# A change to a kernel

A Trainium2 kernel in Tile. Each change is traced through the code before it is run; then its result is given, and at the end why.

## The inputs

From the reference program:

~~~python
D_MODEL = 1024
BATCH = 1
SEQ = 512
DEPTH = 1
N_MEM = 256
GM_GROUPS = 4
GM_DIM = 128
GM_CHUNK = 128
GM_WIDTH = GM_GROUPS * GM_DIM
DN_HEADS = 4
DN_DK = 128
DN_DV = 128
DN_CHUNK = 64
CONV_W = 4
DN_QK = DN_HEADS * DN_DK
DN_V = DN_HEADS * DN_DV
MIX_WIDTH = GM_WIDTH + DN_V
D_FF = 4 * D_MODEL
XA_HEADS = 4
XA_DIM = D_MODEL // XA_HEADS
EPS = 1e-6
IN_SIZES = (GM_WIDTH, GM_WIDTH, DN_QK, DN_QK, DN_V, DN_V, DN_HEADS, DN_HEADS)
D_IN = 2 * GM_WIDTH + 2 * DN_QK + 2 * DN_V + 2 * DN_HEADS
PLE_DIM = 256
ML_HEADS = 4
ML_DQK = 128
ML_DV = 256
ML_CONV = 4
ML_CHUNK = 64
SW_Q_HEADS = 16
SW_KV_HEADS = 4
SW_HEAD_DIM = 64
SW_WINDOW = 128
D_FF_2 = 4 * D_MODEL
ML_QK_W = ML_HEADS * ML_DQK
ML_V_W = ML_HEADS * ML_DV
SW_Q_W = SW_Q_HEADS * SW_HEAD_DIM
SW_KV_W = SW_KV_HEADS * SW_HEAD_DIM
SPLIT_SIZES = (2 * ML_QK_W, ML_V_W, ML_V_W, 2 * ML_HEADS, SW_Q_W, SW_KV_W, SW_KV_W, D_MODEL, D_MODEL)
N_IN = sum(SPLIT_SIZES)
_drawn_inputs = setup_inputs
def setup_inputs(seed=0):
    out = dict(first_inputs(seed))
    for name, value in second_inputs(seed + 1).items():
        if name != "x":
            out[name + "_2"] = value
    return out
def setup_inputs(seed=0):
    import zlib
    import numpy as np
    out = dict(_drawn_inputs(seed))
    spreads = {}
    factors = {'norm_mix': 2.988,
     'gm_ln_g': 8.0,
     'gm_ln_b': 8.0,
     'gm_bs': 6.104,
     'dn_onorm': 6.638,
     'norm_xa': 8.0,
     'norm_mem': 8.0,
     'norm_ffn': 10.263,
     'mlstm_norm_g_2': 4.117,
     'sinks_2': 8.0,
     'norm_ple_g_2': 27.26}
    for name, (base, spread) in spreads.items():
        noise = np.random.default_rng([zlib.crc32(name.encode()), seed]).standard_normal(out[name].shape)
        drawn = base * np.exp(spread * noise) if base else spread * noise
        out[name] = __import__('jax').numpy.asarray(drawn.astype(out[name].dtype))
    for name, factor in factors.items():
        out[name] = (out[name] * factor).astype(out[name].dtype)
    return out
~~~

## The kernel

This version passes the check below. Parts that the changes do not touch are left out, as marked.

~~~python
import math
from contextlib import ExitStack
import numpy as np
import concourse.bass as bass
import concourse.tile as tile
from concourse import mybir
F32 = mybir.dt.float32
F32R = mybir.dt.float32r
I32 = mybir.dt.int32
AF = mybir.ActivationFunctionType
ALU = mybir.AluOpType
AX = mybir.AxisListType
DRAM = bass.MemoryType.DRAM
PSUM = bass.MemoryType.PSUM
P = 128
KT = 8
T = 512
NB = 4
# ... lines 19 to 26 left out
C_ONORM = C_CONV2 + 32
NVEC = C_ONORM + 1
# ... lines 29 to 35 left out
MASKS = ["ident", "upper", "slower", "bd16", "bd32", "m16", "m32", "prev", "cur"]
BMASKS = ["ident16", "half"]
def masks():
    r = np.arange(P)[:, None]
    c = np.arange(P)[None, :]
    m = {"ident": r == c, "upper": r <= c, "slower": r > c}
# ... lines 42 to 51 left out
class Kern:
    def __init__(self, tc, ctx, D, out, dbg=None):
        self.tc, self.nc, self.ctx, self.D, self.out = tc, tc.nc, ctx, D, out
        self.dbg = dbg or {}
        self.const = ctx.enter_context(tc.tile_pool(name="const", bufs=1))
        self.wp = ctx.enter_context(tc.tile_pool(name="wp", bufs=3))
        self.wx, self.wn = None, 0
        self.perm = list(range(13))
        self.dp = ctx.enter_context(tc.tile_pool(name="dr", bufs=1, space=DRAM))
# ... lines 61 to 67 stand in the diff
        self.ps = ctx.enter_context(tc.tile_pool(name="ps", bufs=1, space=PSUM))
        self.n = 0
    def uid(self, s):
        self.n += 1
        return f"{s}_{self.n}"
# ... lines 73 to 75 left out
    def slot(self, i, shape, dt=F32):
# ... lines 77 to 82 left out
    def psc(self, tag, bufs=None):
        return self.pc.tile([P, T], F32, tag=tag, name=self.uid(tag), bufs=bufs)
    def psums(self):
        return self.tc.tile_pool(name=self.uid("pc"), bufs=2, space=PSUM)
    def pss(self):
        return self.ps.tile([P, T], F32, tag="s", name=self.uid("pss"))
# ... lines 89 to 91 left out
    def mask(self, n):
        return self.masks[:, MASKS.index(n), :]
    def maskb(self, n, b=4):
        i = MASKS.index(n)
        return self.masks[:, i:i + 1, :].broadcast_to([P, b, P])
# ... lines 97 to 99 left out
    def vcol(self, name, k):
        c = VCOL[name] + k
        return self.vec[:, c:c + 1]
    def row(self, name, w):
        return self.rows[:, RCOL[name]:RCOL[name] + w]
    def setup(self):
        nc, D = self.nc, self.D
        self.x = self.const.tile([P, KT, T], F32, name="x_fm")
        self.vec = self.const.tile([P, NVEC], F32, name="vec")
        self.ones = self.const.tile([P, P], F32, name="ones")
        nc.vector.memset(self.ones, 1.0)
        ps = self.pss()
        for _ in range(9):
            nc.tensor.matmul(ps[:, :P], self.ones, self.ones, start=True, stop=True)
        nc.scalar.dma_start(self.vec, D["vec"])
        one = self.t(self.tp, [P, 1], "one", bufs=1)
        nc.gpsimd.memset(one, 1.0)
        nc.scalar.activation(one, one, AF.Copy)
        self.load_x(0, 1)
        self.wu = []
        for i in range(4):
            src = D["w_in_u"][i // 2][:, 2 * (i % 2):2 * (i % 2) + 2]
            nxt = lambda a: lambda: self.load_x(a, min(a + 1, KT))
            self.wu.append(self.wload(src, 2, T, [(slice(0, 1), nxt(2 * i + 1)), (slice(1, 2), nxt(2 * i + 2))]))
# ... lines 124 to 129 left out
        nc.sync.dma_start(self.rows, D["rows"].broadcast_to([P, NROW]))
        for c in (VCOL["mlstm_norm_g_2"],):
            nc.vector.tensor_scalar(out=self.vec[:, c:c + 8], in0=self.vec[:, c:c + 8], scalar1=0.5, scalar2=None, op0=ALU.mult)
        c0, c1 = C_CONV1, C_CONV2 + 32
        nc.vector.tensor_scalar(out=self.vec[:, c0:c1], in0=self.vec[:, c0:c1], scalar1=0.5, scalar2=None, op0=ALU.mult)
# ... lines 135 to 137 left out
    def rsqrt(self, pool, v, n, tag):
# ... lines 139 to 144 left out
        for _ in range(3):
# ... lines 146 to 165 left out
        nc.vector.scalar_tensor_tensor(out=a, in0=a, scalar=2.0, in1=s, op0=ALU.mult, op1=ALU.add)
        return a
    def sum_jobs(self, name):
        nc, n = self.nc, 16
        W, S = self.D[name], self.sums[name]
        full = S[0].shape[1] == 4
        def copy(o, i):
            self.tc.keep_in_program_order(nc.scalar.dma_start(o, i))
        def add(o, i):
            self.tc.keep_in_program_order(nc.gpsimd.dma_start(o, i, accum_op=ALU.add))
        def step(i):
            if i < n:
                a, s = W[i], S[i]
                copy(s[:, 1::2], a[:, 0:s.shape[1] // 2])
                for j in range(0, s.shape[1], 2):
                    copy(s[:, j:j + 1], a[:, 2:3])
            if 0 <= i - 1 < n:
                a, s = W[i - 1], S[i - 1]
                add(s[:, 0:1], a[:, 3:4])
                if full:
                    add(s[:, 2:3], a[:, 0:1])
            if 0 <= i - 2 < n:
                s = S[i - 2]
                add(s[:, 1:2], s[:, 0:1])
            if full and 0 <= i - 3 < n:
                s = S[i - 3]
                add(s[:, 3:4], s[:, 1:2])
        self.jobs += [(lambda i=i: step(i)) for i in range(n + 2 + full)]
    def job(self):
        self.calls += 1
        if self.jobs and self.calls % self.every == 0:
# ... lines 197 to 205 left out
    def wload(self, src, kt, n, pieces=None):
        nc = self.nc
        raw, hi, lo = self.wtiles(kt, n)
        for c, then in pieces or [(slice(0, kt), None)]:
            nc.sync.dma_start(raw[:, c], src[:, c])
            if then:
                then()
            nc.scalar.copy(hi[:, c], raw[:, c])
            nc.vector.tensor_tensor(out=lo[:, c], in0=raw[:, c], in1=hi[:, c].bitcast(F32), op=ALU.subtract)
        return hi, lo
    def wgran(self, name, g, n=256, nk=8, pieces=None):
        if self.wx is None:
            self.job()
        src = self.D[name]
        parts = []
        for h in range(nk // 4):
            parts.append(self.wload(src[g, h], 4, n, pieces if h == 0 else None))
        hi = [parts[k // 4][0][:, k % 4] for k in range(nk)]
        lo = [parts[k // 4][1][:, k % 4] for k in range(nk)]
        return hi, lo
    def mm3(self, ps, ah, al, bh, bl, first, last, more=False):
# ... lines 227 to 233 stand in the diff
        for j, o in enumerate(tiles):
            ps = self.psd()
            c = slice(j * P, (j + 1) * P)
            for k in range(nk):
                self.mm3(ps[:, :ncol], wh[k][:, c], wl[k][:, c], xh[k], xl[k], k == 0, k == nk - 1)
            evac(o, ps[:, :ncol])
    def proj_tm(self, w, xh, xl, n, evac, ntt=NB):
        wh, wl = w
# ... lines 242 to 248 left out
    def split_sb(self, hi, lo, src, scale=None):
        nc = self.nc
        if scale is None:
            nc.scalar.copy(hi, src)
            nc.vector.tensor_tensor(out=lo, in0=src, in1=hi.bitcast(F32), op=ALU.subtract)
        else:
            nc.scalar.activation(hi, src, AF.Copy, scale=scale)
            nc.vector.scalar_tensor_tensor(out=lo, in0=src, scalar=scale, in1=hi.bitcast(F32), op0=ALU.mult, op1=ALU.subtract)
    def sq_acc(self, acc, src, k, scale=None, n=T):
        nc = self.nc
        kw = {} if scale is None else {"scale": scale}
        if k == 0:
            nc.scalar.activation(acc, src, AF.Square, **kw)
# ... lines 262 to 269 stand in the diff
        for b in range(ntt):
            nc.tensor.matmul(ps[:, b:b + 1], acc[:, b * P:(b + 1) * P], self.ones[:, 0:1], start=True, stop=True)
        v = self.t(self.tp, [P, ntt], tag + "v")
        nc.vector.tensor_scalar(out=v, in0=ps[:, :ntt], scalar1=1.0 / 1024, scalar2=eps, op0=ALU.mult, op1=ALU.add)
        return self.rsqrt(self.tp, v, ntt, tag)
    def tok_bc(self, rs, tag, ntt=NB, out=None):
        nc = self.nc
        rb = self.t(self.tp, [P, ntt, P], "e1")
        nc.vector.tensor_copy(rb, rs.rearrange("p (b o) -> p b o", o=1).broadcast_to([P, ntt, P]))
        ps = self.pss()
        for b in range(ntt):
            nc.tensor.transpose(ps[:, b * P:(b + 1) * P], rb[:, b], self.mask("ident"))
        bc = self.t(self.tp, [P, ntt * P], "bc", bufs=1) if out is None else out
        nc.scalar.copy(bc, ps[:, :ntt * P])
        return bc
    def norm_tile(self, k, xh, xl, acc, gname):
        self.split_sb(xh[k], xl[k], self.x[:, k], self.vcol(gname, k))
        self.sq_acc(acc, self.x[:, k], k)
    def new_acc(self):
        return self.t(self.tp, [P, T], "acc", bufs=1)
    def conv_silu(self, ps, rs_bc, col, out):
# ... lines 291 to 294 left out
        w = lambda j: self.vec[:, col + j:col + j + 1]
        nc.scalar.activation(c, xr, AF.Copy, scale=w(3))
# ... lines 297 to 299 left out
        th = self.t(self.tp, [P, T], "sq")
        nc.scalar.activation(th, c, AF.Tanh)
        nc.vector.scalar_tensor_tensor(out=out, in0=th, scalar=1.0, in1=c, op0=ALU.add, op1=ALU.mult)
    def mixer(self):
        nc, tc, D = self.nc, self.tc, self.D
        xh, xl = self.pair((0, 1)), self.pair((2, 3))
        acc = self.new_acc()
        for k in range(KT):
            self.norm_tile(k, xh, xl, acc, "norm_mix")
        with tc.tile_pool(name="mx", bufs=2) as mp, self.psums() as self.pc:
            self.mp = mp
            pss = [self.psc(f"c{i // 2}") for i in range(4)]
            for k in range(KT):
                wh, wl = (w[:, k % 2] for w in self.wu[k // 2])
                for o, ps in enumerate(pss):
                    c = slice(o * P, (o + 1) * P)
                    self.mm3(ps, wh[:, c], wl[:, c], xh[k], xl[k], k == 0, k == KT - 1)
# ... lines 317 to 323 stand in the diff
        gw = self.slot(8, [P, 4, T])
        wsT = gw[:, 3].rearrange("p (g t) -> p g t", g=4)
        gr = gw[:, 0:3]
        vs = self.slot(7, [P, NB, 4, P])
        vl = [vs[:, c] for c in range(NB)]
        def ev_u(o, ps):
            xr = self.t(self.tp, [P, T], "e1")
            nc.vector.tensor_tensor(out=xr, in0=ps, in1=bc, op=ALU.mult)
            nc.scalar.activation(gu[:, o], xr, AF.Gelu_apprx_tanh)
        def ev_v(g2):
            ag, ve = self.t(mp, [P, 8, 2], "gt"), self.t(mp, [P, 8], "ge")
            def f(tt, ps):
                v = vl[tt][:, 2 * g2:2 * g2 + 2]
                nc.scalar.activation(v.rearrange("p a b -> p (a b)"), ps, AF.Gelu_apprx_tanh, scale=rs[:, tt:tt + 1])
                st = self.t(mp, [P, 2, 6], "gs", bufs=1)
                for i in range(2):
                    nc.vector.bn_stats(out=st[:, i], in_=v[:, i])
                    nc.vector.bn_aggr(out=ag[:, 2 * tt + i], in_=st[:, i])
                if tt < NB - 1:
                    return
                nc.vector.tensor_scalar(out=ve, in0=ag[:, :, 1], scalar1=EPS, scalar2=None, op0=ALU.add)
                r = self.rsqrt(mp, ve, 8, "gr")
                for j in range(8):
                    d = vl[j // 2][:, 2 * g2 + j % 2]
                    nc.vector.tensor_scalar(out=d, in0=d, scalar1=ag[:, j, 0:1], scalar2=r[:, j:j + 1], op0=ALU.subtract, op1=ALU.mult)
                c = slice(g2 * 256, g2 * 256 + 256)
                for t in range(NB):
                    d2 = vl[t].rearrange("p a b -> p (a b)")[:, c]
                    nc.gpsimd.tensor_tensor(out=d2, in0=d2, in1=gr[:, 0, c], op=ALU.mult)
                    nc.gpsimd.tensor_tensor(out=d2, in0=d2, in1=gr[:, 1, c], op=ALU.add)
            return f
        for o, ps in enumerate(pss):
# ... lines 356 to 358 left out
        nc.gpsimd.tensor_tensor(out=wsT, in0=wsT, in1=self.maskb("upper"), op=ALU.mult)
        nc.sync.dma_start(gr, self.D["gm_rows"].broadcast_to([P, 3, T]))
        self.proj_tm(wv[0], xh, xl, 256, ev_v(0))
        self.proj_tm(self.wgran("w_in_gv", 1), xh, xl, 256, ev_v(1))
        def mix():
            ya_h, ya_l = self.slot(5, [P, 4, T], F32R), self.slot(6, [P, 4, T], F32R)
            for c in range(NB):
                ps = self.psc(f"c{c % 2}")
                for g in range(4):
                    nc.tensor.matmul(ps[:, g * P:(g + 1) * P], vl[c][:, g], wsT[:, g], start=True, stop=True)
                m = self.t(self.tp, [P, 4, P], "e1")
                cs = slice(c * P, (c + 1) * P)
                nc.vector.tensor_tensor(out=m, in0=ps.rearrange("p (g t) -> p g t", g=4), in1=gr[:, 2].rearrange("p (g t) -> p g t", g=4), op=ALU.add)
                nc.vector.tensor_tensor(out=m, in0=m, in1=gu[:, :, cs], op=ALU.mult)
                self.split_sb(ya_h[:, :, cs], ya_l[:, :, cs], m)
            self.ya = ([ya_h[:, k] for k in range(4)], [ya_l[:, k] for k in range(4)])
        return mix
    def add_res(self, o, ps):
        self.nc.vector.tensor_tensor(out=self.x[:, o], in0=ps, in1=self.x[:, o], op=ALU.add)
    def deltanet(self, xh, xl, rs, bc, mix):
        nc, mp = self.nc, self.mp
        ba = self.t(mp, [P, NB, 8], "ba", bufs=1)
        def ev_gate(c0, n):
            def f(tt, ps):
                r = rs[:, tt:tt + 1]
                if c0 + n > T:
                    nc.vector.tensor_scalar(out=ba[:, tt], in0=ps[:, T - c0:n], scalar1=r, scalar2=None, op0=ALU.mult)
                m = min(n, T - c0)
                g = self.t(self.tp, [P, 260], "e1")[:, :m]
                th = self.t(self.tp, [P, 260], "sq")[:, :m]
                nc.vector.tensor_scalar(out=g, in0=ps[:, :m], scalar1=r, scalar2=0.5, op0=ALU.mult, op1=ALU.mult)
# ... lines 390 to 396 stand in the diff
                         lambda o, ps: self.conv_silu(ps, bc, C_CONV1 + 4 * (4 * o + h), qk[h][o]))
        def do_v(h):
            for o in range(2):
                v[h + o] = self.t(mp, [P, T], "dv")
            self.proj_fm(self.wgran("w_in_v", h // 2), xh, xl, (0, 1),
                         lambda o, ps: self.conv_silu(ps, bc, C_CONV1 + 4 * (8 + h + o), v[h + o]))
        def do_gate(g):
            self.proj_tm(self.wgran("w_in_gate", g, 260), xh, xl, 260, ev_gate(260 * g, 260))
# ... lines 405 to 411 stand in the diff
        mix()
        do_v(0)
        pr = self.dn_prep(ba)
        do_gate(0)
        yb_h, yb_l = self.slot(4, [P, 4, T], F32R), self.slot(8, [P, 4, T], F32R)
        do_head(0)
        do_qk(1)
        do_head(1)
        do_qk(2)
        do_v(2)
# ... lines 422 to 432 stand in the diff
        beta, z = m("beta"), m("dz")
        nc.scalar.activation(beta, ba[:, :, 0:4], AF.Tanh, scale=0.5)
        nc.vector.tensor_scalar(out=beta, in0=beta, scalar1=1.0, scalar2=0.5, op0=ALU.add, op1=ALU.mult)
        bias = lambda n: self.row(n, 4).rearrange("p (o h) -> p o h", o=1).broadcast_to([P, NB, 4])
# ... lines 437 to 441 left out
        nc.vector.scalar_tensor_tensor(out=g, in0=sp.rearrange("p (b h) -> p b h", h=4), scalar=-1.0,
                                       in1=ea.rearrange("p (o h) -> p o h", o=1).broadcast_to([P, NB, 4]), op0=ALU.mult, op1=ALU.mult)
        g2 = g.rearrange("p b h -> p (b h)")
        ps = self.psc("c0")
        nc.tensor.matmul(ps[:, 0:16], self.mask("upper"), g2, start=True, stop=True)
# ... lines 447 to 455 left out
    def dn_head(self, h, q, k, v, pr, gate, yb_h, yb_l):
        nc, mp = self.nc, self.mp
        V, TT = nc.vector, nc.vector.tensor_tensor
        blk = lambda ap, b: ap[:, b * P:(b + 1) * P]
        col = lambda ap: ap.rearrange("p (b o) -> p b o", o=1).broadcast_to([P, NB, P])
        b4 = lambda tag, bufs=2: self.t(mp, [P, NB, P], tag, bufs=bufs)
        v4 = lambda ps: ps.rearrange("p (b t) -> p b t", b=NB)
        ident = self.mask("ident")
        e = str(h % 2)
        psc = lambda: self.psc("c" + e)
        def transp(src):
            ps = psc()
            for b in range(NB):
                nc.tensor.transpose(blk(ps, b), blk(src, b), ident)
            return ps
        def mm4(lhs, rhs):
            ps = psc()
            for b in range(NB):
                nc.tensor.matmul(blk(ps, b), lhs(b), rhs(b), start=True, stop=True)
# ... lines 475 to 477 left out
        for b in range(NB):
            nc.scalar.activation(blk(psq, b), blk(psq, b), AF.Square, accum_out=ss[:, 0, b:b + 1])
        psk = transp(k)
        for b in range(NB):
            nc.scalar.activation(blk(psq, b), blk(psk, b), AF.Square, accum_out=ss[:, 1, b:b + 1])
        s2 = ss.rearrange("p a b -> p (a b)")
        V.tensor_scalar(out=s2, in0=s2, scalar1=EPS, scalar2=None, op0=ALU.add)
        r = self.rsqrt(mp, s2, 8, "dr")
        s1 = self.t(mp, [P, NB], "ds1", bufs=1)
        TT(out=s1, in0=r[:, 4:8], in1=r[:, 4:8], op=ALU.mult)
        TT(out=s1, in0=s1, in1=pr["beta"][:, :, h], op=ALU.mult)
        kd = self.t(mp, [P, NB], "dkd", bufs=1)
        TT(out=kd, in0=s1, in1=pr["wl"][:, :, h], op=ALU.mult)
        ri = self.t(mp, [P, NB], "dvi", bufs=1)
# ... lines 492 to 506 stand in the diff
        psQ = mm4(lambda b: blk(k, b), lambda b: blk(q, b))
# ... lines 508 to 514 stand in the diff
        split = lambda ap, c: ap.rearrange("p b (o c) -> p b o c", c=c)
        def mmp(lhs, rhs, n):
            ps = psc()
            for b in range(NB):
# ... lines 519 to 525 stand in the diff
        Lp, Rp = b32("dVb")[:, :, :16], b32("dY")[:, :, :16]
        nc.scalar.copy(Lp, psL)
# ... lines 528 to 535 stand in the diff
            n, m = 15 - j, j + 1
            nc.vector.tensor_tensor(out=Ob[:, :n, :m], in0=Lb[:, m:, j:m].broadcast_to([32, n, m]),
               in1=Tb[:, j:m, :m].broadcast_to([32, n, m]), op=ALU.mult)
            nc.vector.tensor_tensor(out=Tb[:, m:, :m], in0=Tb[:, m:, :m], in1=Ob[:, :n, :m], op=ALU.subtract)
        for b in range(NB):
            nc.sync.dma_start(Rp[:, b], Tb[8 * b:8 * b + 8])
        T_ = b32("dTb")
        TT(out=split(T_, 16), in0=split(Rp, 16).broadcast_to([P, NB, 2, 16]),
           in1=split(self.bmask("half"), 16).broadcast_to([P, NB, 2, 16]), op=ALU.mult)
        Md = masked(Md, "m16")
        masked(Mo, "m32")
        for lv, Mx in ((16, Md), (32, Mo)):
            psY = mmp(Mx, lambda b: T_[:, b], 32)
            Vb = b32("dVb")
            V.transpose(flat(Vb), flat(T_))
            nc.vector.tensor_tensor(out=split(Vt, 32), in0=split(Vb, 32).broadcast_to([P, NB, 4, 32]),
               in1=split(self.maskb("bd32"), 32), op=ALU.mult)
            Y = b32("dY")
            nc.scalar.copy(Y, psY)
# ... lines 555 to 558 left out
        nc.scalar.activation(Zs, Z, AF.Copy, scale=-1.0)
        V.transpose(flat(Zt), flat(Zs))
        for i in (0, 64):
            nc.scalar.copy(Vt[i:i + 32, :, i + 32:i + 64], Zt[i + 32:i + 64])
        Tt = Md
        ps = psc()
        for b in range(NB):
            nc.tensor.transpose(ps[0:64, b * P:b * P + 64], Vt[0:64, b, 0:64], ident[0:64, 0:64])
        nc.scalar.copy(Tt[0:64, :, 0:64], v4(ps)[0:64, :, 0:64])
        psA = psc()
        for b in range(NB):
            nc.tensor.matmul(psA[64:128, b * P:b * P + 64], M[0:64, b, 64:128], Tt[0:64, b, 0:64], start=True, stop=True)
        A = b4("dA" + e, 1)
        nc.scalar.copy(A[64:128, :, 0:64], v4(psA)[64:128, :, 0:64])
        psV = psc()
        for b in range(NB):
            nc.tensor.matmul(psV[0:64, b * P:b * P + 64], A[64:128, b, 0:64], Vt[64:128, b, 64:128], start=True, stop=True)
        TT(out=Vt[0:64, :, 64:128], in0=Vt[0:64, :, 64:128], in1=v4(psV)[0:64, :, 0:64], op=ALU.subtract)
        psu = mm4(lambda b: Vt[:, b], lambda b: vt[:, b])
        up, wT = vt, ked
        nc.scalar.copy(up, v4(psu))
        psw = mm4(lambda b: ked[:, b], lambda b: Vt[:, b])
        nc.scalar.copy(wT, v4(psw))
        o = b4("do", 1)
        S = None
        for b in range(NB):
            if b == 0:
                vn = up[:, 0]
            else:
                ps1 = psc()
# ... lines 589 to 592 left out
            if b < NB - 1:
                ps2 = psc()
                nc.tensor.matmul(ps2[:, :P], kdec[:, b], vn, start=True, stop=True)
                S = self.t(mp, [P, P], "dS" + e)
                if b == 0:
                    V.tensor_copy(S, ps2[:, :P])
                else:
                    V.scalar_tensor_tensor(out=S, in0=S0, scalar=pr["edl"][:, b, h:h + 1], in1=ps2[:, :P], op0=ALU.mult, op1=ALU.add)
            ps3 = psc()
            nc.tensor.matmul(ps3[:, :P], QKT[:, b], vn, start=True, stop=True)
            if b == 0:
                nc.scalar.copy(o[:, 0], ps3[:, :P])
            else:
                nc.tensor.matmul(ps3[:, P:2 * P], blk(q, b), S0, start=True, stop=True)
                nc.scalar.activation(o[:, b], ps3[:, P:2 * P], AF.Copy, scale=ed[:, b])
# ... lines 608 to 611 left out
            nc.scalar.activation(junk[:, b], o[:, b], AF.Square, accum_out=so[:, b:b + 1])
        sc = self.t(mp, [P, NB], "dsc")
        V.tensor_scalar(out=sc, in0=r[:, 0:4], scalar1=P ** -0.5, scalar2=None, op0=ALU.mult)
        TT(out=so, in0=so, in1=sc, op=ALU.mult)
        TT(out=so, in0=so, in1=sc, op=ALU.mult)
# ... lines 617 to 628 stand in the diff
        def ev(o, ps):
            self.add_res(o, ps)
            self.norm_tile(o, xh, xl, acc, "norm_xa")
        for g in range(4):
# ... lines 633 to 639 stand in the diff
        acc = self.t(self.tp, [P, M], "acc", bufs=1)
        for k in range(KT):
            raw = self.t(self.tp, [P, M], "e1")
            nc.sync.dma_start(raw, self.D["mem"][:, k])
            self.split_sb(mh[:, k], ml[:, k], raw, self.vcol("norm_mem", k))
            self.sq_acc(acc, raw, k, n=M)
        rs = self.tok_rs(acc, "rsm", 2)
        bc = self.tok_bc(rs, "bcm", 2)
        ah, al = [mh[:, k] for k in range(KT)], [ml[:, k] for k in range(KT)]
        kh, kl = self.slot(2, [P, KT, M], F32R), self.slot(3, [P, KT, M], F32R)
        def ev_k(o, ps):
            t = self.t(self.tp, [P, M], "e1")
            nc.vector.tensor_tensor(out=t, in0=ps, in1=bc, op=ALU.mult)
# ... lines 653 to 658 stand in the diff
                c = slice(256 * g, 256 * g + 256)
                self.split_sb(vh[:, tt, c], vl[:, tt, c], ps, rs[:, tt:tt + 1])
# ... lines 661 to 666 stand in the diff
        kh, kl, vh, vl = mem
        rs = self.tok_rs(acc, "rs")
        ident = self.mask("ident")
        oh, ol = [], []
        with self.tc.tile_pool(name="xa", bufs=2) as xp, self.psums() as self.pc:
            sc, nsc = self.t(xp, [P, NB], "sc", bufs=1), self.t(xp, [P, NB], "nsc", bufs=1)
            nc.vector.tensor_scalar(out=sc, in0=rs, scalar1=1.0 / 16, scalar2=None, op0=ALU.mult)
            nc.vector.tensor_scalar(out=nsc, in0=sc, scalar1=-1.0, scalar2=None, op0=ALU.mult)
            qs = []
            for h in range(4):
                q = self.slot((0, 1, 7, 4)[h], [P, 4, T], F32R)
                def ev_q(o, ps, q=q):
                    self.split_sb(q[:, o], q[:, 2 + o], ps)
                self.proj_fm(self.wgran("xa_wq", h), xh, xl, (0, 1), ev_q)
                qs.append(q)
                pT = self.t(xp, [P, 4, T], "pT", F32R)
                for t2 in range(2):
                    ps = self.psc("sc").rearrange("p (i m) -> p i m", i=2)
                    for i in range(2):
                        c = slice((2 * t2 + i) * P, (2 * t2 + i + 1) * P)
                        for k in range(2):
                            self.mm3(ps[:, i], q[:, k, c], q[:, 2 + k, c], kh[:, 2 * h + k], kl[:, 2 * h + k], k == 0, k == 1)
# ... lines 689 to 693 left out
                    for i in range(2):
                        nc.scalar.activation(p[:, i], ps[:, i], AF.Exp, bias=mx[:, i:i + 1], scale=sc[:, 2 * t2 + i:2 * t2 + i + 1], accum_out=sm[:, i:i + 1])
# ... lines 696 to 698 left out
                    pt = self.psc("pt", 1).rearrange("p (m i t) -> p m i t", m=2, i=2)
                    for m in range(2):
                        for i in range(2):
                            nc.tensor.transpose(pt[:, m, i], p[:, i, m * P:(m + 1) * P], ident)
                    c = slice(256 * t2, 256 * t2 + 256)
                    pv = pt.rearrange("p m i t -> p m (i t)")
                    self.split_sb(pT[:, 0:2, c], pT[:, 2:4, c], pv)
                for o in range(2):
                    ps = self.psc("po", 1)
                    f = slice((2 * h + o) * P, (2 * h + o + 1) * P)
                    for m in range(2):
                        self.mm3(ps, vh[:, m, f], vl[:, m, f], pT[:, m], pT[:, 2 + m], m == 0, m == 1)
                    if o == 0:
                        O = self.slot((0, 1, 7, 4)[h], [P, 4, T], F32R)
                    self.split_sb(O[:, o], O[:, 2 + o], ps)
                    oh.append(O[:, o])
                    ol.append(O[:, 2 + o])
        xh, xl = self.pair((2, 3)), self.pair((5, 6))
        acc = self.new_acc()
        def ev(o, ps):
            self.add_res(o, ps)
            self.norm_tile(o, xh, xl, acc, "norm_ffn")
# ... lines 721 to 723 left out
        return xh, xl, acc
    def st_operand(self, slots):
        t = [self.slot(i, [P, 2, 4, 256], F32R) for i in slots]
        hi = [t[6][:, 0], t[4][:, 0], t[4][:, 1], t[0][:, 0], t[0][:, 1], t[2][:, 0], t[2][:, 1]]
        lo = [t[6][:, 1], t[5][:, 0], t[5][:, 1], t[1][:, 0], t[1][:, 1], t[3][:, 0], t[3][:, 1]]
        return t, hi, lo
    def st_fill(self, H, k, e1, e2):
        nc = self.nc
        TT, STT = nc.vector.tensor_tensor, nc.vector.scalar_tensor_tensor
# ... lines 733 to 735 left out
        TT(out=ms[:, 3], in0=e2[:, h[1]], in1=e1[:, h[1]], op=ALU.subtract)
        TT(out=ms[:, 1], in0=e1[:, h[0]], in1=e1[:, h[1]], op=ALU.subtract)
        STT(out=ms[:, 2], in0=ms[:, 3], scalar=-1.0, in1=e1[:, h[0]], op0=ALU.mult, op1=ALU.subtract)
        STT(out=ms[:, 0], in0=ms[:, 2], scalar=-1.0, in1=e2[:, h[0]], op0=ALU.mult, op1=ALU.subtract)
        self.split_sb(t[6][:, 0, k], t[6][:, 1, k], e1[:, h[0]])
        self.split_sb(t[4][:, :, k], t[5][:, :, k], e2.rearrange("p (a c) -> p a c", a=2))
        self.split_sb(t[2][:, :, k], t[3][:, :, k], ms[:, 2:4])
        self.split_sb(t[0][:, :, k], t[1][:, :, k], ms[:, 0:2])
    def st_weights(self, name, g):
# ... lines 745 to 747 left out
        def part(srcs, n=2, first=0):
            raw, hi, lo = self.wtiles(2, T)
# ... lines 750 to 770 left out
    def st_gemm(self, name, g, H, o1, post):
        nc = self.nc
        TT = nc.vector.tensor_tensor
        w = self.st_weights(name, g)
        _, hi, lo = H
# ... lines 776 to 778 left out
        def prod(i, ps, m, first):
            ah, al = w[i]
# ... lines 781 to 783 left out
        def add(n, t, ps, op=ALU.add):
# ... lines 785 to 801 left out
    def ffn(self, w1, w2, xh, xl, acc, slots, post):
        nc = self.nc
        with self.tc.tile_pool(name=self.uid("px"), bufs=4, space=PSUM) as self.px:
            bc = None
            for q in range(4):
                H = None
                for g in range(4):
# ... lines 809 to 811 left out
                    if bc is None:
                        bc = self.tok_bc(self.tok_rs(acc, "rs"), "bc")
# ... lines 814 to 818 left out
                    H = H or self.st_operand(slots)
# ... lines 820 to 822 left out
    def between(self):
        nc = self.nc
        g12 = self.t(self.tp, [P, KT], "g12", bufs=1)
        c1, c2 = VCOL["norm_final"], VCOL["norm_mix_g_2"]
        nc.vector.tensor_tensor(out=g12, in0=self.vec[:, c1:c1 + 8], in1=self.vec[:, c2:c2 + 8], op=ALU.mult)
        ops = None
        def ev(o):
# ... lines 830 to 832 left out
            xh, xl, acc, acc2 = ops
# ... lines 834 to 836 left out
        def fin():
            self.dump("x3", self.x)
            xh, xl, acc, acc2 = ops
            r1 = self.tok_rs(acc, "rs")
            ps = self.pss()
            for b in range(NB):
                nc.tensor.matmul(ps[:, b:b + 1], acc2[:, b * P:(b + 1) * P], self.ones[:, 0:1], start=True, stop=True)
            v = self.t(self.tp, [P, NB], "rs2v")
            nc.vector.tensor_tensor(out=v, in0=ps[:, :NB], in1=r1, op=ALU.mult)
            nc.vector.tensor_tensor(out=v, in0=v, in1=r1, op=ALU.mult)
            nc.vector.tensor_scalar(out=v, in0=v, scalar1=1.0 / 1024, scalar2=EPS, op0=ALU.mult, op1=ALU.add)
            r2 = self.rsqrt(self.tp, v, NB, "rs2")
            nc.vector.tensor_tensor(out=r2, in0=r2, in1=r1, op=ALU.mult)
            bc = self.tok_bc(r2, "bc")
            b1 = self.tok_bc(r1, "bc", out=self.slot(8, [P, T]))
            def late():
                for k in range(KT):
                    nc.vector.scalar_tensor_tensor(out=self.x[:, k], in0=self.x[:, k], scalar=self.vcol("norm_final", k), in1=b1, op0=ALU.mult, op1=ALU.mult)
                self.dump("x4", self.x)
            return xh, xl, r2, bc, late
        return ev, fin
    def mixer2(self, xh, xl, rs, bc, late):
        nc, tc = self.nc, self.tc
        with tc.tile_pool(name="sw0", bufs=1) as s0:
# ... lines 861 to 864 left out
                def f(o, ps):
                    t = self.t(self.tp, [P, T], "e1")
                    nc.vector.tensor_tensor(out=t, in0=ps, in1=bc, op=ALU.mult)
                    nc.scalar.activation(dst[o // 4][:, o % 4], t, AF.Tanh, scale=0.5)
# ... lines 869 to 871 left out
            with tc.tile_pool(name="ml", bufs=2) as mp, self.psums() as self.pc:
# ... lines 873 to 883 left out
            with tc.tile_pool(name="sw", bufs=2) as mp, self.psums() as self.pc:
                self.mp = mp
                self.swa(xh, xl, rs, ksw, vhl, ybf, {1: lambda: gate_a(2), 2: lambda: gate_a(3)})
            with tc.tile_pool(name="sgb", bufs=1) as sgb:
# ... lines 888 to 890 left out
                ah, al = self.pair((0, 1)), self.pair((2, 3))
# ... lines 892 to 898 left out
                bh = self.pair((4, 5))
# ... lines 900 to 912 left out
    def mlstm(self, xh, xl, rs, bc, yaf, late, between):
        nc, mp = self.nc, self.mp
        gt = self.t(mp, [P, NB, 8], "gt", bufs=1)
        pr = None
        W = 258
        for h in range(4):
# ... lines 919 to 942 left out
            if h == 0:
                pr = self.ml_prep(gt)
            fin = self.ml_head(h, q, k, va, tho, pr, yaf)
# ... lines 946 to 950 left out
    def ml_prep(self, gt):
        nc, mp = self.nc, self.mp
        TT, TS = nc.vector.tensor_tensor, nc.vector.tensor_scalar
# ... lines 954 to 958 left out
        ps = self.psc("m0")
        nc.tensor.matmul(ps[:, 0:16], self.mask("upper"), sp, start=True, stop=True)
# ... lines 961 to 965 left out
        TT(out=c, in0=gt[:, :, 0:4], in1=b, op=ALU.subtract)
# ... lines 967 to 972 left out
                nc.tensor.transpose(pc[:, tt], cb[:, tt], self.mask("ident"))
# ... lines 974 to 985 left out
        TT(out=mu, in0=mp_, in1=rm, op=ALU.max)
        TT(out=e[:, 0], in0=mp_, in1=mu, op=ALU.subtract)
        TT(out=e[:, 1], in0=rm, in1=mu, op=ALU.subtract)
        nc.vector.scalar_tensor_tensor(out=e[:, 2], in0=b, scalar=-1.0, in1=mu, op0=ALU.mult, op1=ALU.subtract)
        TT(out=e[:, 3], in0=mp_, in1=ml, op=ALU.subtract)
        TT(out=e[:, 4], in0=cm, in1=ml, op=ALU.subtract)
        TT(out=e[:, 5], in0=c, in1=cm, op=ALU.subtract)
# ... lines 993 to 996 left out
    def ml_head(self, h, q, k, va, tho, pr, yaf):
        nc, mp = self.nc, self.mp
        TT, TS, STT = nc.vector.tensor_tensor, nc.vector.tensor_scalar, nc.vector.scalar_tensor_tensor
        W = 258
        ident = self.mask("ident")
        ev = str(h % 2)
        psc = lambda: self.psc("m" + ev)
        blk = lambda ap, b: ap[:, b * P:(b + 1) * P]
        v4 = lambda ps: ps.rearrange("p (b t) -> p b t", b=NB)
# ... lines 1006 to 1011 left out
        E = self.t(mp, [P, NB, P], "E" + ev)
        for tt in range(NB):
            TS(out=E[:, tt], in0=pR[:, tt], scalar1=pr["c"][:, tt, h:h + 1], scalar2=0.0, op0=ALU.subtract, op1=ALU.max)
        nc.scalar.activation(E, E, AF.Exp, scale=-1.0)
        nc.vector.tensor_tensor(out=E, in0=E, in1=self.maskb("upper"), op=ALU.mult)
# ... lines 1017 to 1020 left out
        TT(out=PT, in0=v4(pS), in1=E, op=ALU.mult)
# ... lines 1022 to 1025 left out
        TT(out=kw, in0=v4(pk)[:, :NB - 1], in1=hc("kw")[:, :NB - 1].broadcast_to([P, NB - 1, P]), op=ALU.mult)
# ... lines 1027 to 1029 left out
        for tt in range(NB):
            be, al = pr["be"][:, tt, h:h + 1], pr["al"][:, tt, h:h + 1]
# ... lines 1032 to 1049 left out
        def fin():
            den, rd = self.t(mp, [P, NB], "den"), self.t(mp, [P, NB], "rd")
            STT(out=rd, in0=hh[:, :, 256], scalar=-1.0, in1=hh[:, :, 256], op0=ALU.mult, op1=ALU.max)
            TT(out=rd, in0=rd, in1=pr["em"][:, :, h], op=ALU.max)
            nc.vector.reciprocal(rd, rd)
            TT(out=ss, in0=ss, in1=rd, op=ALU.mult)
            TT(out=ss, in0=ss, in1=rd, op=ALU.mult)
            TS(out=ss, in0=ss, scalar1=1.0 / 256, scalar2=EPS, op0=ALU.mult, op1=ALU.add)
            f = self.rsqrt(mp, ss, NB, "mr")
            TT(out=f, in0=f, in1=rd, op=ALU.mult)
            for tt in range(NB):
                if tt % 2:
                    nc.scalar.activation(tho[:, tt], tho[:, tt], AF.Copy, scale=f[:, tt:tt + 1])
                else:
                    TS(out=tho[:, tt], in0=tho[:, tt], scalar1=f[:, tt:tt + 1], scalar2=None, op0=ALU.mult)
            for i in range(2):
                o = 2 * h + i
                py = psc()
                for tt in range(NB):
                    nc.tensor.transpose(blk(py, tt), tho[:, tt, i * P:(i + 1) * P], ident)
                nc.scalar.activation(yaf[o // 4][:, o % 4], py, AF.Copy, scale=self.vcol("mlstm_norm_g_2", o))
        return fin
    def swa(self, xh, xl, rs, ksw, vhl, ybf, between):
        nc, mp = self.nc, self.mp
        TT, TS, STT = nc.vector.tensor_tensor, nc.vector.tensor_scalar, nc.vector.scalar_tensor_tensor
        ident = self.mask("ident")
        sc = self.t(mp, [P, NB], "sc", bufs=1)
# ... lines 1077 to 1080 left out
        for j in range(4):
# ... lines 1082 to 1089 left out
            kd = self.t(mp, [P, 2, T], "kd", F32R, bufs=1)
# ... lines 1091 to 1143 left out
    def tail(self):
        nc = self.nc
        raw = self.t(self.fp, [P, 2, T], "p", bufs=1)
# ... lines 1147 to 1153 left out
        def ple():
            xh, xl, acc = ops
            self.dump("x6", self.x)
            ph = self.slot(8, [P, 4, T], F32R)
            for i in range(2):
                self.split_sb(ph[:, i], ph[:, 2 + i], raw[:, i])
            pp = [self.slot(i, [P, 4, T]) for i in (2, 3)]
            def ev_p(o, ps):
                nc.scalar.copy(pp[o // 4][:, o % 4], ps)
# ... lines 1163 to 1166 left out
            rs = self.tok_rs(acc, "rs")
            bc = self.tok_bc(rs, "bc")
            acc3 = self.new_acc()
            def ev_g(o, ps, c=slice(0, T), sq=None):
# ... lines 1171 to 1173 left out
                nc.vector.tensor_tensor(out=t, in0=ps, in1=bc[:, c], op=ALU.mult)
                nc.scalar.activation(t, t, AF.Tanh, scale=0.5)
                nc.vector.scalar_tensor_tensor(out=t, in0=t, scalar=1.0, in1=pp[o // 4][:, o % 4, c], op0=ALU.add, op1=ALU.mult)
                nc.vector.scalar_tensor_tensor(out=x, in0=t, scalar=0.5, in1=x, op0=ALU.mult, op1=ALU.add)
                if sq is None:
                    self.sq_acc(acc3[:, c], x, o, n=n)
                else:
                    nc.scalar.activation(sq, x, AF.Square)
                nc.scalar.activation(x, x, AF.Copy, scale=self.vcol("final_norm_g_2", o))
# ... lines 1183 to 1185 left out
            sq = self.slot(5, [P, 2, T])
            ys = [y[:, i] for y in (self.slot(6, [P, 2, 1024]), self.slot(8, [P, 2, 1024])) for i in range(2)]
            one = self.ones[:, 0:1]
            def gate(h):
                cs = slice(256 * h, 256 * h + 256)
                xs = [[a[:, cs] for a in z] for z in (xh, xl)]
                self.proj_fm((wh, wl), *xs, (6, 7), lambda o, ps: ev_g(o, ps, cs, sq[:, o - 6, cs]), ncol=256)
            def stat(h):
                v = self.t(self.tp, [P, 2], f"rs{h}v", bufs=1)
                ps = self.pss()
                for b in range(2):
                    t = slice(256 * h + b * P, 256 * h + b * P + P)
                    nc.tensor.matmul(ps[:, b:b + 1], acc3[:, t], one, start=True, stop=False)
                    nc.tensor.matmul(ps[:, b:b + 1], sq[:, 0, t], one, start=False, stop=False)
                    nc.tensor.matmul(ps[:, b:b + 1], sq[:, 1, t], one, start=False, stop=True)
                nc.vector.tensor_scalar(out=v, in0=ps[:, 0:2], scalar1=1.0 / 1024, scalar2=EPS, op0=ALU.mult, op1=ALU.add)
                r = self.rsqrt(self.tp, v, 2, f"rs{h}")
                return [r[:, b:b + 1] for b in range(2)]
            def leave(b, bank, r):
                for i in range(2):
                    ps = bank()
                    for k in range(4):
                        nc.tensor.transpose(ps[:, k * P:(k + 1) * P], self.x[:, 4 * i + k, b * P:(b + 1) * P], self.mask("ident"))
                    o = ys[b][:, i * T:(i + 1) * T]
                    if i:
                        nc.scalar.activation(o, ps, AF.Copy, scale=r)
# ... lines 1212 to 1215 left out
            with self.psums() as self.pc:
                gate(0)
                r = stat(0)
                gate(1)
                r += stat(1)
                for b in range(NB):
                    leave(b, (lambda: self.psc(f"t{b % 2}")) if b < 2 else self.psd, r[b])
        return ev, ple
def body(tc, D, out, dbg=None):
# ... lines 1225 to 1235 stand in the diff
        K.every = 1
        with tc.tile_pool(name="fp", bufs=1) as K.fp:
            K.sp2 = K.wx = K.fp
            ev, fin = K.between()
            K.ffn("ffn_w1", "ffn_w2", *op, (0, 1, 4, 7, 8, 9, 10), ev)
            K.wx = None
            op2 = fin()
        K.sum_jobs("w_down_2")
        K.every = 2
        K.perm = [2, 3, 5, 6, 0, 1, 4, 7, 8]
        mh, ml = K.mixer2(*op2)
        K.perm = list(range(13))
        xh, xl = K.pair((0, 1)), K.pair((4, 7))
        acc = K.new_acc()
        def ev(o, ps):
            K.nc.vector.scalar_tensor_tensor(out=K.x[:, o], in0=ps, scalar=0.5, in1=K.x[:, o], op0=ALU.mult, op1=ALU.add)
            K.norm_tile(o, xh, xl, acc, "norm_mlp_g_2")
        for g in range(4):
            K.proj_fm(K.wgran("w_out_2", g), mh, ml, (2 * g, 2 * g + 1), ev)
        K.dump("x5", K.x)
        with tc.tile_pool(name="fp", bufs=1) as K.fp:
            K.sp2 = K.wx = K.fp
            ev, ple = K.tail()
            K.ffn("w_up_2", "w_down_2", xh, xl, acc, (2, 3, 5, 6, 8, 9, 10), ev)
# ... lines 1260 to 1270 left out
def layout(i):
    a = {n: np.asarray(v) for n, v in i.items()}
    sq = lambda n: a[n][0]
    o = {}
    o["x"], o["mem"], o["p"] = fm(a["x"][0]), fm(a["mem"][0]), fm(a["p_2"][0, 0])
    vec = [colpack(a[n].reshape(-1)) for n in VEC8]
    for n, nt in (("dn_conv", 12), ("conv_qk_2", 8)):
        vec.append(sq(n).reshape(4, nt, P).transpose(2, 1, 0).reshape(P, 4 * nt))
    vec.append(colpack(a["dn_onorm"].reshape(-1)))
    o["vec"] = np.ascontiguousarray(np.concatenate(vec, axis=1))
    o["rows"] = np.concatenate([a[n].reshape(1, -1) for n, _ in ROWS], axis=1)
    o["masks"] = masks()
    w = sq("w_in")
# ... lines 1284 to 1288 left out
    o["gm_ws"] = np.ascontiguousarray(sq("gm_ws").transpose(2, 0, 1))
    o["gm_rows"] = np.concatenate([a[n].reshape(1, 1, -1) for n in ("gm_ln_g", "gm_ln_b", "gm_bs")], axis=1)
    o["w_out_a"], o["w_out_b"] = gran(sq("w_out")[:512]), gran(sq("w_out")[512:])
    for n in ("xa_wq", "xa_wk", "xa_wv", "xa_wo", "ffn_w1", "w_out_2", "w_up_2", "w_ple_gate_2"):
        o["w_ple_gate" if n == "w_ple_gate_2" else n] = gran(sq(n))
    for n in ("ffn_w2", "w_down_2"):
        w = sq(n)
        o[n] = np.ascontiguousarray(np.concatenate([halves(w[1024 * q:1024 * q + 1024]) for q in range(4)], axis=0))
    w = sq("w_in_2")
# ... lines 1298 to 1303 left out
    o["w_br_a"], o["w_br_b"] = gran(sq("w_branch_a_2")), gran(sq("w_branch_b_2"))
    o["w_ple_proj"] = np.ascontiguousarray(sq("w_ple_proj_2").reshape(2, P, 4, 256).transpose(2, 1, 0, 3))
    return o
OUTS = [(NB, P, KT * P)]
# ... lines 1308 to 1321 left out
~~~

## The check

Each version is built for the chip and then run in the instruction-level simulator with its race detector on. The run must end, and the outputs must be finite and agree with the reference within bounds. A version can fail by a data race, a semaphore race, a deadlock, NaN or inf, wrong values, a read of memory that it has not written, or a refusal by the build. The simulator fills memory that was never written with NaN and refuses most reads of bytes that still belong to an earlier tile. Tile gives a tile its slot at its first write; tiles of one tag take their slots in the order in which the code first writes them, while other ready work may be reordered; a deadlock over slots is found when the kernel is built.

## Change 1, to the kernel above

~~~diff
--- before.py
+++ after.py
@@ -61,7 +61,6 @@
         self.sums = {n: [self.dp.tile([P, m, T], F32, tag=f"{n}{g}", name=f"sums_{n}_{g}") for g in range(16)]
                      for n, m in (("ffn_w2", 2), ("w_down_2", 4))}
         self.jobs, self.calls, self.every = [], 0, 1
-        self.adder = tc.nc.gpsimd
         self.sp = ctx.enter_context(tc.tile_pool(name="sp", bufs=1))
         self.tp = ctx.enter_context(tc.tile_pool(name="tp", bufs=2))
         self.pd = ctx.enter_context(tc.tile_pool(name="pd", bufs=3, space=PSUM))
@@ -227,7 +226,7 @@
         mm = self.nc.tensor.matmul
         mm(ps, ah, bh, start=first, stop=False, skip_group_check=more)
         mm(ps, ah, bl, start=False, stop=False, skip_group_check=more)
-        mm(ps, al, bh, start=False, stop=last, skip_group_check=more)
+        self.last_mm = mm(ps, al, bh, start=False, stop=last, skip_group_check=more)
     def proj_fm(self, w, xh, xl, tiles, evac, ncol=T, pool=None):
         wh, wl = w
         nk = len(xh)
@@ -262,8 +261,7 @@
         else:
             sq = self.t(self.tp, [P, n], "sq")
             nc.scalar.activation(sq, src, AF.Square, **kw)
-            eng = self.adder if k < KT - 1 else nc.vector
-            eng.tensor_tensor(out=acc, in0=acc, in1=sq, op=ALU.add)
+            nc.vector.tensor_tensor(out=acc, in0=acc, in1=sq, op=ALU.add)
     def tok_rs(self, acc, tag, ntt=NB, eps=EPS, mul=None):
         nc = self.nc
         ps = self.pss()
@@ -317,7 +315,10 @@
             rs = self.tok_rs(acc, "rs")
             bc = self.tok_bc(rs, "bc")
             mix = self.gm(xh, xl, rs, bc, pss)
-            self.deltanet(xh, xl, rs, bc, mix)
+            fins = self.deltanet(xh, xl, rs, bc, mix)
+            self.sum_jobs("ffn_w2")
+            self.every = 3
+            return self.memory(fins)
     def gm(self, xh, xl, rs, bc, pss):
         nc, mp = self.nc, self.mp
         gu = self.slot(4, [P, 4, T])
@@ -390,7 +391,7 @@
                 nc.scalar.activation(th, g, AF.Tanh)
                 nc.vector.scalar_tensor_tensor(out=gate[:, tt, c0:c0 + m], in0=th, scalar=1.0, in1=g, op0=ALU.add, op1=ALU.mult)
             return f
-        qk, v = {}, {}
+        qk, v, fins = {}, {}, []
         def do_qk(h):
             qk[h] = self.t(mp, [P, T], "dq"), self.t(mp, [P, T], "dk")
             self.proj_fm(self.wgran("w_in_qk", h), xh, xl, (0, 1),
@@ -405,7 +406,7 @@
         def do_wa(g):
             self.proj_fm(self.wgran("w_out_a", g, nk=4), *self.ya, (2 * g, 2 * g + 1), self.add_res)
         def do_head(h):
-            self.dn_head(h, *qk[h], v[h], pr, gate, yb_h, yb_l)
+            fins.append(self.dn_head(h, *qk[h], v[h], pr, gate, yb_h, yb_l))
         gate = self.t(mp, [P, NB, T], "gate", bufs=1)
         do_gate(1)
         do_qk(0)
@@ -422,11 +423,16 @@
         do_head(2)
         do_wa(0)
         do_qk(3)
+        self.behind(fins[0])
         do_head(3)
         do_wa(1)
         do_wa(2)
         do_wa(3)
         self.yb = ([yb_h[:, k] for k in range(4)], [yb_l[:, k] for k in range(4)])
+        return fins
+    def behind(self, f):
+        with self.tc.issue_after(self.last_mm.ins):
+            f()
     def dn_prep(self, ba):
         nc, mp = self.nc, self.mp
         m = lambda tag: self.t(mp, [P, NB, 4], tag, bufs=1)
@@ -492,15 +498,17 @@
         TT(out=ri, in0=ss[:, 1], in1=r[:, 4:8], op=ALU.mult)
         ed = pr["edec"][:, :, h:h + 1]
         slg = b4("slg", 1)
-        nc.gpsimd.tensor_tensor(out=slg, in0=self.maskb("slower"), in1=pr["g"][:, :, h:h + 1].broadcast_to([P, NB, P]), op=ALU.mult)
+        for b in range(NB):
+            nc.scalar.activation(slg[:, b], self.mask("slower"), AF.Copy, scale=pr["g"][:, b, h:h + 1])
         psD = mm4(lambda b: slg[:, b], lambda b: self.mask("upper"))
         E = slg
         nc.scalar.activation(E, v4(psD), AF.Exp)
-        nc.gpsimd.tensor_tensor(out=E, in0=E, in1=self.maskb("upper"), op=ALU.mult)
-        TT(out=E, in0=E, in1=col(s1), op=ALU.mult)
+        for b in range(NB):
+            V.scalar_tensor_tensor(out=E[:, b], in0=E[:, b], scalar=s1[:, b:b + 1], in1=self.mask("upper"), op0=ALU.mult, op1=ALU.mult)
         kdec, ked, vt = b4("kdec"), b4("ked"), b4("vt")
-        TT(out=ked, in0=v4(psk), in1=ed.broadcast_to([P, NB, P]), op=ALU.mult)
-        TT(out=kdec[:, :NB - 1], in0=v4(psk)[:, :NB - 1], in1=col(kd)[:, :NB - 1], op=ALU.mult)
+        scaled = lambda out, ps, f, n=NB: [nc.scalar.activation(out[:, b], blk(ps, b), AF.Copy, scale=f(b)) for b in range(n)]
+        scaled(ked, psk, lambda b: ed[:, b])
+        scaled(kdec, psk, lambda b: kd[:, b:b + 1], NB - 1)
         psG = mm4(lambda b: blk(k, b), lambda b: blk(k, b))
         M = b4("dM")
         TT(out=M, in0=v4(psG), in1=E, op=ALU.mult)
@@ -508,7 +516,7 @@
         QKT = b4("QKT")
         TT(out=QKT, in0=v4(psQ), in1=E, op=ALU.mult)
         psv = transp(v)
-        TT(out=vt, in0=v4(psv), in1=col(ri), op=ALU.mult)
+        scaled(vt, psv, lambda b: ri[:, b:b + 1])
         b32 = lambda tag: self.t(mp, [P, NB, 32], tag + e, bufs=1)
         vn_ = lambda ps, n: ps[:, :NB * n].rearrange("p (b c) -> p b c", b=NB)
         flat = lambda ap: ap.rearrange("p b c -> p (b c)")
@@ -519,7 +527,7 @@
                 nc.tensor.matmul(ps[:, b * n:(b + 1) * n], lhs[:, b], rhs(b), start=True, stop=True)
             return vn_(ps, n)
         def masked(out, n):
-            nc.gpsimd.tensor_tensor(out=out, in0=M, in1=self.maskb(n), op=ALU.mult)
+            TT(out=out, in0=M, in1=self.maskb(n), op=ALU.mult)
             return out
         Md = masked(b4("dT"), "bd16")
         psL = mmp(Md, lambda b: self.bmask("ident16")[:, 0, :16], 16)
@@ -528,8 +536,8 @@
         Vt, Mo = b4("dV"), b4("dA" + e, 1)
         bl = lambda t, o: t[0:32].rearrange("p b c -> p (b c)")[:, o:o + 256].rearrange("p (r c) -> p r c", r=16)
         Lb, Tb, Ob = bl(Vt, 0), bl(Vt, 256), bl(Mo, 0)
-        nc.gpsimd.memset(Tb, 0.0)
-        nc.gpsimd.memset(flat(Tb)[:, 0::17], 1.0)
+        V.memset(Tb, 0.0)
+        V.memset(flat(Tb)[:, 0::17], 1.0)
         for b in range(NB):
             nc.sync.dma_start(Lb[8 * b:8 * b + 8], Lp[:, b])
         for j in range(15):
@@ -617,12 +625,15 @@
         V.tensor_scalar(out=so, in0=so, scalar1=1.0 / P, scalar2=EPS, op0=ALU.mult, op1=ALU.add)
         f = self.rsqrt(mp, so, 4, "do")
         TT(out=sc, in0=sc, in1=f, op=ALU.mult)
-        nc.gpsimd.tensor_tensor(out=o, in0=o, in1=gate[:, :, h * P:(h + 1) * P], op=ALU.mult)
-        TT(out=o, in0=o, in1=col(sc), op=ALU.mult)
-        psy = psc()
+        TT(out=o, in0=o, in1=gate[:, :, h * P:(h + 1) * P], op=ALU.mult)
         for b in range(NB):
-            nc.tensor.transpose(blk(psy, b), o[:, b], ident)
-        self.split_sb(yb_h[:, h], yb_l[:, h], psy, self.vec[:, C_ONORM:C_ONORM + 1])
+            nc.scalar.activation(o[:, b], o[:, b], AF.Copy, scale=sc[:, b:b + 1])
+        def fin():
+            psy = psc()
+            for b in range(NB):
+                nc.tensor.transpose(blk(psy, b), o[:, b], ident)
+            self.split_sb(yb_h[:, h], yb_l[:, h], psy, self.vec[:, C_ONORM:C_ONORM + 1])
+        return fin
     def w_out1(self):
         xh, xl = self.pair((9, 10)), self.pair((11, 12))
         acc = self.new_acc()
@@ -633,7 +644,7 @@
             self.proj_fm(self.wgran("w_out_b", g, nk=4), *self.yb, (2 * g, 2 * g + 1), ev)
         self.dump("x1", self.x)
         return xh, xl, acc
-    def memory(self):
+    def memory(self, fins):
         nc = self.nc
         M = 256
         mh, ml = self.slot(0, [P, KT, M], F32R), self.slot(1, [P, KT, M], F32R)
@@ -653,6 +664,8 @@
             self.split_sb(kh[:, o], kl[:, o], t)
         for g in range(4):
             self.proj_fm(self.wgran("xa_wk", g), ah, al, (2 * g, 2 * g + 1), ev_k, ncol=M)
+            if g == 0:
+                self.behind(fins[1])
         vh, vl = self.slot(5, [P, 2, 1024], F32R), self.slot(6, [P, 2, 1024], F32R)
         def ev_v(g):
             def f(tt, ps):
@@ -661,6 +674,9 @@
             return f
         for g in range(4):
             self.proj_tm(self.wgran("xa_wv", g), ah, al, 256, ev_v(g), ntt=2)
+            if g == 1:
+                self.behind(fins[2])
+        fins[3]()
         return kh, kl, vh, vl
     def xattn(self, xh, xl, acc, mem):
         nc = self.nc
@@ -1225,11 +1241,7 @@
     with ExitStack() as ctx:
         K = Kern(tc, ctx, D, out, dbg)
         K.setup()
-        K.mixer()
-        K.adder = K.nc.vector
-        K.sum_jobs("ffn_w2")
-        K.every = 3
-        mem = K.memory()
+        mem = K.mixer()
         with tc.tile_pool(name="sp2", bufs=1) as K.sp2:
             op = K.w_out1()
             op = K.xattn(*op, mem)
~~~

### Trace

1. The hunks, in the diff's order:
   - `self.adder` is removed.
   - `mm3` stores its third matmul in `self.last_mm`.
   - `sq_acc` always adds on the Vector engine.
   - `mixer` collects `fins` and calls `self.memory(fins)` while pools "mx" and `pc` are open.
   - `deltanet` gets a list `fins`, and `do_head` appends the result of `dn_head`.
   - `self.behind(fins[0])` comes between `do_qk(3)` and `do_head(3)`. `behind` wraps a call in `issue_after`.
   - `slg` is made by four ScalarE copies. The `E` mask and scale become four `scalar_tensor_tensor`. `ked`, `kdec` and `vt` are evacuated by ScalarE from c0/c1 banks.
   - `masked`, the `Tb` memsets and the gate product move from GpSimd to Vector.
   - The end of `dn_head` becomes a closure `fin`: psum tag "c"+e, reads of `o`, writes to `yb_h`/`yb_l`.
   - `memory` calls fins[1] after the g == 0 keys, fins[2] after the g == 1 values, and fins[3] at the end.
   - `body` takes `mem` from `K.mixer()`.

2. `last_mm` and `sq_acc`. The first read of `self.last_mm` is in `behind(fins[0])`, after many `mm3` calls, the latest being in `do_qk(3)`. The name is written before it is read. `sq_acc` keeps `acc`, in0 and in1 with only the engine changed. No other use of `adder` is printed beyond the lines removed with it. Closed.

3. Scaled copies. `scale=pr["g"][:, b, h:h + 1]`, `kd[:, b:b + 1]`, `ed[:, b]` and `ri[:, b:b + 1]` are each [P, 1] in SBUF. The Trainium skill (ScalarE: Activation LUTs) allows a per-partition scale operand. For `ked` and `kdec` the source is `blk(psk, b)`, a PSUM read of 128 columns, which ScalarE may make. `kdec` covers b = 0..2, as the old slice `[:, :NB - 1]` did. `ed[:, b]` from `pr["edec"][:, :, h:h + 1]` is [P, 1]. The values match the old products. Closed.

4. `E`. Per block, `(E * s1) * upper` equals the old `E * upper * col(s1)`. The inputs `E` and the mask are both SBUF tiles with 128 partitions, so both start in quadrant 0. `masked` has the same operands on another engine. `V.memset(flat(Tb)[:, 0::17], 1.0)` follows `V.memset(Tb, 0.0)` on overlapping bytes, an ordering that Tile tracks. Closed.

5. The gate product and the final scaling. Old: `o*gate`, then `*sc`. New: `o*gate` on Vector, then `o[:, b]` times `sc[:, b:b + 1]` on ScalarE in place. The same value results, and `sc` is complete at `TT(out=sc, in0=sc, in1=f)`. Closed.

6. The closure `fin`: which tiles does it hold, and how long? It holds `o`, `psc` (tag "c" + e), `h`, `yb_h` and `yb_l`. Each `dn_head` call has its own scope, so no closure sees another head's `o`. The naming is right. The tile is `o = b4("do", 1)`, with `b4 = lambda tag, bufs=2: self.t(mp, [P, NB, P], tag, bufs=bufs)`. Tag "do" therefore has one slot, shared by all four heads. The body of `self.t` is left out, but `b4` hands it this tag and bufs=1.

   The order of uses after the change is:
   - head 0 writes o0
   - head 1 writes o1
   - head 2 writes o2
   - fins[0] reads o0
   - head 3 writes o3
   - in `memory`, fins[1] reads o1, fins[2] reads o2, fins[3] reads o3

   Before the change, head 0's transposes of `o` came before head 1 began, so the single slot passed from head to head.

7. Can o1 get the slot before fins[0] has read o0? A tile's release depends on all its accessors. The accessors of o0 include `nc.tensor.transpose(blk(psy, b), o[:, b], ident)` in fins[0]. The first write of o1 is `nc.scalar.copy(o[:, 0], ps3[:, :P])` in head 1, and it waits for that release. Could the scheduler pull fins[0] forward, since other ready work may be reordered? That has to be tested against what fins[0] itself needs.

8. What fins[0] needs. Head 0 has e = "0", so `psy` is a tile of tag "c0" in a pool with `bufs=2`. `psc()` is called when the closure runs, after head 2's code, and head 2 also has e = "0". Tiles of one tag are first written in code order, so `psy` of head 0 comes after every c0 tile of head 2. Head 2's c0 tiles include `ps3` for b = 0. The next c0 tiles are those of b = 1: `ps1`, `ps2` and `ps3`.

   With two slots, the `ps2` of b = 1 has to reuse the slot of the `ps3` of b = 0 (the order is ps2(0), ps3(0), ps1(1), ps2(1)). That slot frees only after `nc.scalar.copy(o[:, 0], ps3[:, :P])` of head 2, which writes o2. Lines 589 to 592 are left out. Whatever c0 tiles they may add, `ps2` and `ps3` for b = 1 and b = 2 and `ps3` for b = 3 are printed and still pass through the two slots.

9. What o2 needs. o2 takes the single "do" slot after o1, because first writes within a tag keep code order. Two facts follow:
   - o2 requires the release of o1, which requires o1 to be written at all.
   - o1 requires the release of o0, which requires fins[0].

   The cycle is: fins[0]'s `psy` → head 2's c0 tiles freed → o2 written → o1 released → o1 written → o0 released → fins[0] has read o0. It has no exit, even without the `issue_after` edge.

10. A second cycle, independent of that one. The release of o1 needs fins[1], whose `psy` has tag "c1". fins[1] runs after head 3, whose tiles also have tag "c1". Head 3's `ps3` tiles free only when o3 is written. o3 follows o2, which waits for o1's release and so for fins[1]. The "do" slot stands in this loop too.

11. Does the `issue_after` edge matter? `last_mm` for fins[0] is the last matmul of `do_qk(3)`. It writes a `psd` bank, and the third `psd` tile before it is one of `do_wa(0)`. It adds a further constraint on the PE, but the cycles close without it.

12. The remaining places. PSUM: `pd` 3, `ps` 1, and c0 and c1 at 2 each give 8 banks, unchanged. `memory` uses `pd` and `ps` plus the closures' c0/c1 while `pc` is open. Slots 0 to 3 are retaken after the projections have read them, while 4 and 8 hold `yb` until the fins have filled them. fins[3] precedes the end of `memory`, so all of `yb` is written before `w_out1` reads it. No fault is met earlier here.

13. Weighing. The arithmetic changes close. Could the fault instead appear as a stale read of o0 after o1 has overwritten it? No: the slot is not handed over before all of o0's accessors are done, so the fault is a wait and not a read. The single "do" slot with its readers deferred past two later heads gives a cycle on every schedule. A deadlock over slots is found when the kernel is built. The forecast is a deadlock at the first write of o1 in head 1.

Verdict before the run: it deadlocks (chance of passing: 3 in 100).

### Result

The version deadlocked.

~~~text
DeadlockException: Deadlock detected!
Tile dq_426_2378 (needed by I-2426, InstTensorScalarPtr from kernel.py::300) is waiting for a slot of tag 'dq' of pool 'mx' (bufs=2); all of that tag's slots are held by dq_243_1518, dq_324_1889.
Tile do_301_1815 (needed by I-1822, InstTensorCopy from kernel.py::612) is waiting for a slot of tag 'do' of pool 'mx' (bufs=1); all of that tag's slots are held by do_220_1444.
Tile c1_310_1836 (needed by I-1837, InstMatmult from kernel.py::597) is waiting for a slot of tag 'c1' of pool 'pc_27' (bufs=2); all of that tag's slots are held by c1_304_1820, c1_309_1831.
Tile c0_407_2291 (needed by I-2292, InstMatmult from kernel.py::597) is waiting for a slot of tag 'c0' of pool 'pc_27' (bufs=2); all of that tag's slots are held by c0_401_2275, c0_406_2286.
Tile wh_654_3664 (needed by I-3667, InstTensorCopy from kernel.py::212) is waiting for a slot of tag 'wh' of pool 'wp' (bufs=3); all of that tag's slots are held by wh_634_3530, wh_640_3576, wh_647_3620.
Tile wr_672_3749 (needed by I-3752, InstDMACopy from kernel.py::209) is waiting for a slot of tag 'wr' of pool 'wp' (bufs=2); all of that tag's slots are held by wr_653_3663, wr_669_3743.
If the tiles on a line above must be live at the same time, raise bufs= for their tag or give some of them another tag.
  line 1330, in kernel: with tile.TileContext(nc) as tc:
~~~

## Trying a fix

Steps 6 to 10 found it: `do_301_1815`, head 1's o, waits for the one slot of 'do' held by `do_220_1444`, head 0's, awaiting fins[0]; the other lines follow. Each result must outlive its head; its own, already consumed `gate` slice holds it without new space.

~~~diff
--- before.py
+++ after.py
@@ -626,11 +626,12 @@
         f = self.rsqrt(mp, so, 4, "do")
         TT(out=sc, in0=sc, in1=f, op=ALU.mult)
-        TT(out=o, in0=o, in1=gate[:, :, h * P:(h + 1) * P], op=ALU.mult)
+        y = gate[:, :, h * P:(h + 1) * P]
+        TT(out=y, in0=o, in1=y, op=ALU.mult)
         for b in range(NB):
-            nc.scalar.activation(o[:, b], o[:, b], AF.Copy, scale=sc[:, b:b + 1])
+            nc.scalar.activation(y[:, b], y[:, b], AF.Copy, scale=sc[:, b:b + 1])
         def fin():
             psy = psc()
             for b in range(NB):
-                nc.tensor.transpose(blk(psy, b), o[:, b], ident)
+                nc.tensor.transpose(blk(psy, b), y[:, b], ident)
             self.split_sb(yb_h[:, h], yb_l[:, h], psy, self.vec[:, C_ONORM:C_ONORM + 1])
         return fin
~~~

The last access to `o` is now inside its own head, so the single slot passes on before the deferred transposes. `gate` is one tile of `mx`, open through `memory`, and the four slices are disjoint. The product has equal input and output patterns, so the values stay. No SBUF or PSUM is added. The remaining risk is a fault that the deadlock hid, such as a c0 or c1 order or a retaken slot inside `memory`; none shows in the printed code. Chance of passing: 87 in 100.

The patched version passed the check.

The run confirms that the patch cures the fault for the check; it was not run on a chip. The deferral stays in full, but the whole `gate` tile now lives until `fins[3]`, and the product overwrites the gate. "equal input and output patterns" holds for `y` only: `o` steps 128 elements per block, `y` 512. No other printed tile is read by a closure from a slot that later heads take.

## Why change 1 failed

The deciding rule is Tile's: slots are given at first write, and within one tag in code order; a slot passes on only after every access to its tile. With one slot, a reader deferred past the next tile's writer makes that writer wait for it; here the reader's own `psy` comes after head 2's c0 tiles, which need the same 'do' slot to drain. Before the change the transposes stood inside `dn_head`, ahead of the next head's first write of `o`, and the same order kept the PSUM tags moving.

On a chip. The build stops while the instructions are being ordered, so no program exists and nothing reaches a chip.

The trace in hindsight. The forecast was right. Steps 6, 7 and 9 decided it, and the message bears out the wait at head 1's first copy into `o`.

Step 8 is false in "has to reuse the slot of the `ps3` of b = 0". The other slot keeps circulating through `ps1`, `ps2` and `ps3` of b = 1. By the tile names, the stop likely comes at `ps1` of b = 2 (c0_407 in head 2, c1_310 in head 1), once two `ps3` tiles wait. The cycle stands.

The second cycle, in step 10, was not shown apart by the failing run. The patched version lacks both, because the closures no longer read `o`. Step 11's claim that the cycles close without the `issue_after` edge agrees with the code but was not run alone.

To carry over. When a tile's last reader is deferred into a closure, list for every tag the closure touches what is first written between definition and call. If that work needs the slot the closure must free, and the closure in turn must wait for that work, for instance because its own tile queues behind it, the build finds a cycle.
